# Transformer layer: two attention branches, gated merge, convolutional feed-forward network

A Trainium2 kernel in Tile, and a series of changes to it. Each change is traced through the code, then its result is given.

The kernel keeps float32 accuracy by splitting operands into a high and a low F32R part and issuing three matmuls per product; the large projections run as seven-product block multiplications. Weights stream in units through the sync queue, are split ahead of use, and feed matmuls into "mm" PSUM banks, which Scalar and Vector empty. Attention work (row loads, normalisation, transposes, scores, softmax, values) is put on a timeline by `plan` and traced at high priority among the matmuls of the projection units, while feed-forward post-processing waits in `queue`. Staging tiles come from tagged pools such as "s" (56 slots), "t", "u" and "p", and intermediate rows and heads pass through DRAM tiles. Tile derives the semaphores from reads and writes, and `keep_in_program_order` pins chosen instructions to code order.

## The inputs

The reference program's inputs, by name, type and shape:

~~~text
x: float32 [1, 512, 2048]
norm_mix: float32 [1, 2048]
w_in: float32 [1, 2048, 8704]
a_q_norm: float32 [1, 128]
a_k_norm: float32 [1, 128]
a_sink: float32 [1, 8]
b_q_norm: float32 [1, 128]
b_k_norm: float32 [1, 128]
b_rpb: float32 [1, 8, 15, 31]
w_branch_a: float32 [1, 1024, 2048]
w_branch_b: float32 [1, 1024, 2048]
w_out: float32 [1, 2048, 2048]
norm_ffn: float32 [1, 2048]
w_up: float32 [1, 2048, 11264]
conv_w: float32 [1, 3, 11264]
conv_b: float32 [1, 11264]
w_down: float32 [1, 5632, 2048]
~~~

## The kernel

This version passes the check below. Parts that the changes do not touch are left out, as marked.

~~~python
import math
from collections import deque
from contextlib import ExitStack
from functools import partial
import concourse.bass as bass
import concourse.tile as tile
from concourse import mybir
from concourse.masks import make_identity
from concourse._compat import with_exitstack
F32 = mybir.dt.float32
F32R = mybir.dt.float32r
AF = mybir.ActivationFunctionType
ALU = mybir.AluOpType
AX = mybir.AxisListType
PSUM = bass.MemoryType.PSUM
P = 128
D = 2048
S = 512
NT = S // P
KD = D // P
D_FF = 5632
HD = 128
EPS = 1e-6
ISQ = 1.0 / math.sqrt(HD)
KEPT = (("gffn", 16), ("conv_w", 264), ("conv_b", 88))
SMALLS = (("gqb", 1), ("gkb", 1), ("sink", 8), ("gqa", 128), ("gka", 128),
          ("cos", 256), ("sin", 256), ("mask_a", 384))
N_SLOTS, N_EXTRA, N_P, N_TR, N_QR, AHEAD = 56, 8, 8, 4, 7, 400
FILL, EDGE, WARM = 124, 120, 8
FIRST_HEAD, BETWEEN_HEADS, AHEAD_OF_ROWS = 24, 9.5, 5
READY = (2, 4, 6, 9, 12, 15, 16, 16)
LOADS = 1, 2, 3, 5, 6, 7, 8, 9
FORMS = 2, 0, 1, 4, 3, 6, 5
LAST_ORDER = 0, 5, 3, 4, 2, 6, 1
SPLITS_0 = {(0, 0): (3, 4), (0, 1): (5,), (0, 2): (6, 0), (0, 4): (1,), (0, 5): (2,),
            (1, 0): (3,), (1, 1): (4,), (1, 2): (5,), (1, 3): (6,)}
SPLITS = 3, 4, 5, 7, 8, 9, 10, 11
AHEAD_OF_SPLITS = 5, 6, 7, 9, 10, 11, 12
C_QA, C_KVA, C_QB, C_KB, C_VB, C_GA, C_GB = 0, 1024, 1536, 2560, 3584, 4608, 6656
# ... lines 40 to 46 left out
):
    nc = tc.nc
    pool = lambda name, bufs, **kw: ctx.enter_context(tc.tile_pool(name=name, bufs=bufs, **kw))
# ... lines 50 to 53 left out
    pool("edge", 1, side="right").tile([P, EDGE], F32, tag="edge", name="edge")
    opened = {name: ExitStack() for name in ("inner", "loads", "rest")}
    def open_(stack, name, **kw):
        return opened[stack].enter_context(
            tc.tile_pool(name=name, bufs=1, reuse_waits="tile", **kw))
# ... lines 59 to 67 left out
    def slot(dt=F32):
        return big.tile([P, S], dt, tag="s", name="s", bufs=N_SLOTS)
    def sums_slot(j):
        if j >= N_EXTRA // 4:
            return slot(F32R)
        return extra.tile([P, S], F32R, tag="e", name="e", bufs=N_EXTRA)
    def scratch():
        return tmp["p"].tile([P, S], F32, tag="t", name="t", bufs=tmp["n"])
    def bank(tag):
        banks[tag].rotate(-1)
        bufs = 4 if tag == "mm" else N_TR
        return banks[tag][-1].tile([P, S], F32, tag=tag, name=tag, bufs=bufs)
    def dma(dst, src):
        tc.keep_in_program_order(nc.sync.dma_start(dst, src))
    def mm(o, l, r, start, stop):
        return nc.tensor.matmul(
            o, l, r, start=start, stop=stop, skip_group_check=True).ins
    gmix = const.tile([P, KD], F32, tag="gmix", name="gmix")
    nc.scalar.dma_start(gmix, norm_mix)
    warm = const.tile([P, 1], F32, tag="warm", name="warm")
    nc.vector.memset(warm, 0.0)
    nc.scalar.activation(warm, warm, AF.Square)
    ident = const.tile([P, P], F32, tag="ident", name="ident")
    make_identity(nc, ident)
    mhalf = const.tile([P, 16], F32, tag="mhalf", name="mhalf")
    nc.gpsimd.memset(mhalf, -0.5)
    ones = const.tile([P, P], F32, tag="ones", name="ones")
    nc.gpsimd.memset(ones, 1.0)
    idle = bank("mm")
    for _ in range(WARM):
        nc.tensor.matmul(idle[:, :P], ones, ones, start=True, stop=True)
    nsink = const.tile([P, 8], F32, tag="nsink", name="nsink")
    n_kept = sum(width for _, width in KEPT)
    smalls = const.tile([P, n_kept], F32, tag="smalls", name="smalls")
    fill.tile([P, FILL], F32, tag="fill", name="fill")
    part = {}
    def parts_of(held, names):
        at = 0
        for name, width in names:
            part[name] = held[:, at:at + width]
            at += width
# ... lines 109 to 111 left out
    def load_masks():
        masks = att["rows"].tile([P, 1184], F32, tag="masks", name="masks")
        dma(masks[:, :small_in.shape[1] - n_kept], small_in[:, n_kept:])
        parts_of(masks, SMALLS)
        for name in ("cos", "sin"):
            part[name] = part[name].rearrange("p (t f) -> p t f", t=NT)
        nc.vector.tensor_scalar(nsink, part["sink"], -1.0, None, op0=ALU.mult)
        nc.vector.tensor_scalar(part["gqb"], part["gqb"], ISQ, None, op0=ALU.mult)
        nc.vector.tensor_scalar(part["gqa"], part["gqa"], -1.0, None, op0=ALU.mult)
    steps, units, queue = [], [], deque()
    at = {"load": 0, "sums": 0, "prep": 0, "use": 0}
    keep = tc.keep_in_program_order
    def step(layout, w, cols, acts, evac, k0=0, nk=KD, before=None, pre=None, post=None):
        steps.append(partial(run_step, layout, nk, acts, evac, before, pre, post))
        for k in range(k0, k0 + nk, 2):
            rows = w[k * P:(k + 2) * P]
            units.append(Tiles(
                [rows[:, c:c + n].rearrange("(b p) n -> p b n", p=P) for c, n in cols], len(units)))
    def ready(phase, d):
        while at[phase] < len(units) and at[phase] <= min(at["use"] + d, ffn["limit"]):
            at[phase] += 1
            yield units[at[phase] - 1]
    def load_units(d):
        for u in ready("load", d):
            u.load()
    def prep_to(n, hooks=((), (), ()), **kw):
        for i in range(at["prep"], min(n, ffn["limit"]) + 1):
            load_units(i - at["use"])
            units[i].prep(*hooks, **kw)
            hooks = (), (), ()
            at["prep"] += 1
        run_all(*hooks)
    def run_all(*hooks):
        for works in hooks:
            for work in works:
                work()
# ... lines 148 to 163 left out
    def next_unit():
        u = units[at["use"]]
        at["use"] += 1
        return u
    def run_queued(n):
        with tc.high_priority(offset=AHEAD):
            for _ in range(min(n, len(queue))):
                queue.popleft()()
    timeline, clock = [], {"slot": 0}
    def plan(slot, work, *args):
        timeline.append((slot, len(timeline), partial(work, *args)))
    def run_planned(until):
        timeline.sort()
        with tc.high_priority(offset=AHEAD):
            while timeline and timeline[0][0] <= until:
                timeline.pop(0)[2]()
    def behind_unit():
        return tc.issue_after(last["pe"])
    def run_step(layout, nk, acts, evac, before, pre, post):
# ... lines 183 to 186 left out
        for kb in range(nk // kpb):
# ... lines 188 to 192 left out
            for o in range(outs):
# ... lines 194 to 196 left out
                for a in range(kpb):
# ... lines 198 to 202 left out
                    else:
                        lh, ll, rh, rl = ah[:, c], al[:, c], hi[:, a], lo[:, a]
                    mm(ps[o], lh, rh, k == 0, False)
                    mm(ps[o], lh, rl, False, False)
                    last["pe"] = mm(ps[o], ll, rh, False, k == nk - 1)
                if kb == nk // kpb - 1:
                    with tc.high_priority(offset=2 * AHEAD if timeline else 0):
                        evac(o, ps[o])
        if post:
            post()
    last = {}
    def split(src, alloc=slot, g=None):
        hi, lo = alloc(F32R), alloc(F32R)
        if g is None:
            nc.scalar.copy(hi, src)
            nc.vector.tensor_tensor(lo, src, hi.bitcast(F32), ALU.subtract)
        else:
            last["act"] = nc.scalar.activation(hi, src, AF.Copy, scale=g).ins
            last["dve"] = nc.vector.scalar_tensor_tensor(
                lo, src, g, hi.bitcast(F32), op0=ALU.mult, op1=ALU.subtract).ins
        return hi, lo
    def rs_from(ss, n, count, by, eps):
        nc.vector.tensor_scalar(ss, ss, by / count, eps, op0=ALU.mult, op1=ALU.add)
        nc.gpsimd.tensor_tensor(ss, ss, mhalf[:, :n], ALU.pow)
    def square_sum(name, k, src):
        if k == 0:
            sq = sums[name] = (
                slot() if name == "m" else tmp["p"].tile([P, S], F32, tag="sq", name="sq", bufs=1))
# ... lines 231 to 235 left out
    def row_factor(name):
# ... lines 237 to 241 left out
        rs = const.tile([P, NT], F32, tag="rs" + name, name="rs")
        nc.vector.tensor_scalar(rs, b[:, :NT], 1.0 / D, EPS, op0=ALU.mult, op1=ALU.add)
        if name == "m":
            for by in (1, HD):
                rows["eps", by] = const.tile([P, NT], F32, tag=f"eps{by}", name="eps")
                nc.vector.tensor_scalar(rows["eps", by], rs, by * EPS, None, op0=ALU.mult)
        nc.gpsimd.tensor_tensor(rs, rs, mhalf[:, :NT], ALU.pow)
        def spread():
# ... lines 250 to 255 left out
            row = const.tile([P, S], F32, tag="row", name="row")
# ... lines 257 to 261 left out
    def load_xT(n):
        for k in range(len(xt), len(xt) + n):
            xt.append(slot() if k < KD - 2 else scratch())
            dma(xt[k], x_t[k * P:(k + 1) * P])
# ... lines 266 to 286 left out
    def load_row(src, queue=nc.sync):
        raw = att["rows"].tile([P, 4, HD], F32, tag="qr", name="qr", bufs=N_QR)
        keep(queue.dma_start(raw.rearrange("p h d -> p (h d)"), src))
        return raw
    def head_square(raw, nh, t, sums, by, eps):
        sq = scratch().rearrange("p (h d) -> p h d", d=HD)
        rs = sums[:, t, :nh]
        for h in range(nh):
            nc.scalar.activation(sq[:, h], raw[:, h], AF.Square, accum_out=rs[:, h:h + 1])
        rs_from(rs, nh, HD, by, eps)
    def head_norm(raw, nh, t, sums):
        nc.vector.tensor_tensor(
            raw[:, :nh], raw[:, :nh],
            sums[:, t, :nh].unsqueeze(2).to_broadcast([P, nh, HD]), ALU.mult)
    def rotary(raw, nh, g, t):
        nc.vector.tensor_tensor(
            raw[:, :nh], raw[:, :nh], g.unsqueeze(1).to_broadcast([P, nh, HD]), ALU.mult)
# ... lines 304 to 311 left out
        nc.vector.tensor_tensor(r4[:, :, 1], a[:, :, 1], b[:, :, 0], ALU.add)
    def heads_T(tiles, h, g=None, grid=False):
        b = bank("tr")
        bv = b.rearrange("p (c r) -> p r c", r=8)
        for t in range(NT):
            o = bv[:, 2 * t:2 * t + 2] if grid else b[:, t * P:(t + 1) * P]
            with behind_unit():
                nc.tensor.transpose(o, tiles[t][:, h], ident)
        return split(b, g=g)
    class Rows:
        def __init__(self, src, nh, first, every, g=None, on_row=None, scaled=False, queue=nc.sync):
            self.src, self.nh, self.g, self.on_row, self.scaled = src, nh, g, on_row, scaled
            self.queue = queue
            self.tiles, self.loaded = [None] * NT, [None] * NT
            self.sums = small.tile([P, NT, 4], F32, tag="rq", name="rq", bufs=5)
            for t in range(NT):
                plan(first + every * t - AHEAD_OF_ROWS, self.load, t)
                plan(first + every * t, self.work, t)
        def load(self, t):
            self.loaded[t] = load_row(self.src[:, t], self.queue)
        def work(self, t):
            raw, nh = self.loaded[t], self.nh
            if self.on_row:
                self.on_row(t, raw)
            by = HD if self.scaled else 1
            head_square(raw, nh, t, self.sums, by,
                        EPS if self.g is None else rows["eps", by][:, t:t + 1])
            if not self.scaled:
                head_norm(raw, nh, t, self.sums)
            if self.g is not None:
                rotary(raw, nh, part[self.g], t)
            self.tiles[t] = raw
    def split_rows(vh, vl, src, rs):
        nc.scalar.activation(vh, src, AF.Copy, scale=rs)
        nc.vector.scalar_tensor_tensor(
            vl, src, rs, vh.bitcast(F32), op0=ALU.mult, op1=ALU.subtract)
    dram = pool("dram", 1, space=bass.MemoryType.DRAM)
    out_a = [dram.tile([P, S], F32, name=f"out_a{h}") for h in range(8)]
    out_b = [dram.tile([P, S], F32, name=f"out_b{h}") for h in range(8)]
    raw_v = [dram.tile([P, 2, S], F32, name=f"raw_v{p}") for p in range(4)]
    raw_a = [dram.tile([P, NT, S], F32, name=f"raw_a{i}") for i in range(3)]
    raw_b = [dram.tile([P, NT, S], F32, name=f"raw_b{p}") for p in range(4)]
    def project_v(half, **kw):
        def evac(m, ps):
            if m % 2 == 0:
                held["v"] = quad("u")
            nc.scalar.copy(held["v"][:, m % 2], ps)
            if m % 2:
                nc.gpsimd.dma_start(raw_v[2 * half + m // 2], held["v"])
        step("f", w_in, [(C_VB + half * S, S)], hT, evac, **kw)
    def project_b(pair, **kw):
        def evac(t, ps):
            o = scratch()
            nc.scalar.activation(o, ps, AF.Copy, scale=rows["rs"][:, t:t + 1])
            nc.scalar.dma_start(raw_b[pair][:, t], o)
        step("t", w_in, [(C_QB + pair * 256, 256), (C_KB + pair * 256, 256)], hT, evac,
             **kw)
    def heads_b(pair):
        first = FIRST_HEAD + BETWEEN_HEADS * (8 + 2 * pair)
        r = Rows(raw_b[pair], 4, first - 15, 2, queue=nc.gpsimd)
        q, k, v, held_v = [None] * 2, [None] * 2, [None] * 2, [None] * 2
        def load_v(h):
            held_v[h] = load_row(raw_v[pair][:, h], nc.gpsimd)
        def head_v(h):
            vt = att["rows"].tile([P, S + 64], F32, tag="v", name="v", bufs=2)
            nc.vector.tensor_tensor(
                vt[:, :S].rearrange("p (c r) -> p c r", r=8),
                held_v[h].rearrange("p h d -> p (h d)").rearrange("p (r c) -> p c r", r=8),
                rows["m"].rearrange("p (r c) -> p c r", r=8), ALU.mult)
            nc.scalar.copy(vt[:, S:], vt[:, :64])
            held_v[h] = vt
        def head_v_T(h):
            b = bank("tr")
            for i in range(4):
                k0 = (S - 64, 64, 192, 320)[i]
                with behind_unit():
                    nc.tensor.transpose(
                        b[:, i * P:(i + 1) * P], held_v[h][:, k0:k0 + P], ident)
            v[h] = split(b)
        def head(dst, i, h, g):
            dst[i] = heads_T(r.tiles, h, part[g], grid=True)
        for i in range(2):
            at_v = first + (-10, -2)[i]
            plan(at_v - AHEAD_OF_ROWS - 4, load_v, i)
            plan(at_v - 3, head_v, i)
            plan(at_v, head_v_T, i)
            plan(first + (-6, -2)[i], head, q, i, i, "gqb")
            plan(first + (-4, 0)[i], head, k, i, 2 + i, "gkb")
            head_b(pair * 2 + i, first + BETWEEN_HEADS * i, q, k, v, i)
    def heads_a():
        vh, vl = [], []
        def row_v(t, raw):
            if t % 2 == 0:
                vh.append(slot(F32R))
                vl.append(slot(F32R))
            half = slice((t % 2) * 256, (t % 2) * 256 + 256)
            split_rows(vh[-1][:, half], vl[-1][:, half],
                       raw[:, 2:].rearrange("p h d -> p (h d)"), rows["rs"][:, t:t + 1])
        def head(r, dst, h):
            dst[h] = heads_T(r.tiles, h)
        kv, k = Rows(raw_a[0], 2, 0, 2, "gka", on_row=row_v), [None] * 2
        for h in range(2):
            plan(12 + 2 * h, head, kv, k, h)
        for half in range(2):
            first = FIRST_HEAD + BETWEEN_HEADS * 4 * half
            r = Rows(raw_a[1 + half], 4, (8, 40)[half], 3, "gqa", scaled=True)
            q = [None] * 4
            for i in range(4):
                plan(first - 5 + 3 * i, head, r, q, i)
                head_a(half * 4 + i, first + BETWEEN_HEADS * i, q, k, (vh, vl), r.sums, i)
    BANDS = tuple(
        (max(0, j - 1) * P, (min(4, j + 2) - max(0, j - 1)) * P, 0, S, 0) for j in range(4))
    WINDOWS = (0, 256, 0, 192, 64), (64, 256, 0, S, 0), (192, 256, 0, S, 0), (256, 256, 64, S, 0)
    BAND_CHUNKS = tuple(
        (max(0, i - 1), 1, [i * P - BANDS[j][0] for j in range(max(0, i - 1), min(4, i + 2))])
        for i in range(4))
    WINDOW_CHUNKS = (0, 3, (0, P)), (0, 1, (P, 0)), (1, 1, (P, 0)), (2, 1, (P, 0))
    BAND_GROUPS, WINDOW_GROUPS = ((0, 3), (1,), (2,)), ((0, 1), (2, 3))
    class Head:
        def __init__(self, dst, at, q, k, v_at, add_bias, spans, chunks, groups, sink=None, grid=False):
            self.dst, self.q, self.k, self.v_at, self.add_bias = dst, q, k, v_at, add_bias
            self.spans, self.chunks, self.groups = spans, chunks, groups
            self.sink, self.grid, self.p, self.live, self.b = sink, grid, [], [], {}
            for n in range(2):
                plan(at + 1.5 * n, self.scores, 2 * n)
            at += BETWEEN_HEADS + 0.75
            for n in range(len(groups)):
                plan(at + 2.5 * n, self.turn, n)
                plan(at + 2.5 * n + 4, self.values, n)
        def small(self, name):
            return small.tile([P, 4], F32, tag=name, name=name)
        def scores(self, first):
            if first == 0:
                self.nm, self.sm = self.small("nm"), self.small("sm")
            q, k = self.q(), self.k()
            for j in (first, first + 1):
                k0, n, start, end, place = self.spans[j]
                end = min(n, end)
                b = bank("tr")
                qh, ql = q[0][:, j * P:(j + 1) * P], q[1][:, j * P:(j + 1) * P]
                kh, kl = k[0][:, k0:k0 + n], k[1][:, k0:k0 + n]
                with behind_unit():
                    mm(b[:, :n], qh, kh, True, False)
                    mm(b[:, :n], qh, kl, False, False)
                    mm(b[:, :n], ql, kh, False, True)
                s = att["p"].tile([P, 384], F32, tag="p", name="p", bufs=N_P)
                p = s[:, place:place + end - start]
                self.add_bias(j, k0 + start, end - start, b[:, start:end], p, self.nm[:, j:j + 1])
                if end - start < n:
                    gap = (0, place) if place else (end - start, n)
                    nc.gpsimd.memset(s[:, gap[0]:gap[1]], 0.0)
                self.p.append(s)
                self.live.append(p)
            nm = self.nm
            for j in (first, first + 1):
                p = self.live[j]
                nc.scalar.activation(
                    p, p, AF.Exp, bias=nm[:, j:j + 1], scale=-1.0,
                    accum_out=self.sm[:, j:j + 1])
            if first == 2:
                if self.sink is not None:
                    es = self.small("es")
                    nc.scalar.activation(
                        es, nm, AF.Exp, bias=part["sink"][:, self.sink:self.sink + 1])
                    nc.vector.tensor_tensor(self.sm, self.sm, es, ALU.add)
                rc = self.small("rc")
                nc.vector.reciprocal(rc, self.sm)
                for j, p in enumerate(self.live):
                    nc.scalar.activation(p, p, AF.Copy, scale=rc[:, j:j + 1])
        def turn(self, n):
# ... lines 482 to 489 left out
            ph, pl = (
                att["heads"].tile([P, S], F32R, tag=tag, name=tag, bufs=2) for tag in ("ph", "pl"))
# ... lines 492 to 494 left out
        def values(self, n):
# ... lines 496 to 511 left out
            res = att["heads"].tile([P, S], F32, tag="o", name="o", bufs=2)
# ... lines 513 to 518 left out
    def head_b(h, at, q, k, v, i):
        held_bias = {}
        def load_bias():
            held_bias["b"] = att["heads"].tile([P, 640], F32, tag="bias", name="bias", bufs=2)
            dma(held_bias["b"], bias_b[:, h * 640:(h + 1) * 640])
        def add_bias(j, k0, n, ps, s, least):
            off = (0, 192, 192, 448)[j]
            nc.vector.tensor_tensor_reduce(
                s, ps, held_bias["b"][:, off:off + n], scale=-1.0, scalar=3e38,
                op0=ALU.add, op1=ALU.min, accum_out=least)
        plan(at - 6, load_bias)
        Head(out_b[h], at, lambda: q[i], lambda: k[i],
             lambda c: (v[i][0][:, c * P:(c + 1) * P], v[i][1][:, c * P:(c + 1) * P]),
             add_bias, WINDOWS, WINDOW_CHUNKS, WINDOW_GROUPS, grid=True)
    def head_a(h, at, q, k, v, scale, i):
        g = h // 4
        def add_bias(j, k0, n, ps, s, least):
            off = k0 - j * P + P
            nc.vector.tensor_tensor_reduce(
                s, ps, part["mask_a"][:, off:off + n], scale=scale[:, j, i:i + 1],
                scalar=nsink[:, h:h + 1], op0=ALU.add, op1=ALU.min, accum_out=least)
        def v_at(kt):
            c = (kt % 2) * 256 + g * P
            return v[0][kt // 2][:, c:c + P], v[1][kt // 2][:, c:c + P]
        Head(out_a[h], at, lambda: q[i], lambda: k[g], v_at, add_bias,
             BANDS, BAND_CHUNKS, BAND_GROUPS, sink=h)
    early, under_way, windows = deque(), deque(), []
    class Product:
        def __init__(self, w, first, kept, turn):
            self.w, self.first, self.turn = w, first, turn
            self.kept = dram.tile([P, 4, 256], F32, name=f"sums{first}") if kept else None
            self.made = self.ahead = False
        def load(self):
# ... lines 552 to 557 left out
            else:
                dma(f[:, 2:4], self.w[:, 0])
        def sums(self):
            if self.ahead:
                return []
            f = self.f
            add = lambda *args: keep(nc.vector.tensor_tensor(*args, ALU.add))
            return [
                lambda: add(f[:, 4:2:-1], f[:, 1:3],
                            f[:, 3].unsqueeze(1).to_broadcast([P, 2, 256])),
                lambda: add(f[:, 6], f[:, 3], f[:, 1]),
                lambda: add(f[:, 5], f[:, 6], f[:, 0])]
# ... lines 570 to 590 left out
        def prep(self, *hooks):
            forms = []
            for b, (tag, n) in enumerate((("a", 4), ("b", 3))):
                run_all(hooks[b])
                at = 28 if self.turn and b else 16
                hi, lo = (
                    ffn[tag].tile(
# ... lines 598 to 607 left out
    def load_tile():
        return ffn["f"].tile(
            [P, ffn["width"], 256], F32, tag="f", name="f", bufs=ffn["bufs"])
# ... lines 611 to 622 left out
    def quad(tag):
        return ffn["q"].tile([P, 2, S], F32, tag=tag, name=tag, bufs=2)
# ... lines 625 to 633 left out
    def forms(src):
# ... lines 635 to 641 left out
        return [(o[:, :256], o[:, 256:]) for o in res]
    def products(w, pairs, acts, evac, before=None, after=None, kept=(), total=None, layout="f", final=None):
        n, ps = len(pairs), []
        def product(u, i, f):
            (wh, wl), (ah, al) = u.parts[f], acts[i][f]
            for m in range(2):
                o, s = ps[f][:, m * 256:(m + 1) * 256], slice(m * P, (m + 1) * P)
                lh, ll, rh, rl = (
                    (wh[:, s], wl[:, s], ah, al) if layout == "f" else
                    (ah[:, s], al[:, s], wh, wl))
                mm(o, lh, rh, i == m == 0, False)
                mm(o, lh, rl, False, False)
                last["pe"] = mm(o, ll, rh, False, i == n - 1 and m == 1)
        def run():
            for i in range(n):
                if before:
                    before(i)
                u = next_unit()
                order = (0, 1, 2, 3, 5, 6, 4) if i == n - 1 else range(7)
                if not final or i < n - 2:
                    for f in order:
                        if i == 0:
                            ps.append(bank("mm"))
                        product(u, i, f)
                elif i == n - 2:
                    for f in LAST_ORDER:
                        product(u, i, f)
                        product(units[-1], i + 1, f)
                    combine_last(ps, total, final)
                if final and i == n - 3:
                    units[-1].prep_alone()
                advance(*(combine(ps, evac, total) if i == n - 1 and not final else ()))
                run_queued(1)
                if after:
                    after(i)
        steps.append(run)
        for i in range(n):
            u = Product(w[pairs[i]], len(units), i in kept, i == 0)
            units.append(u)
            if i in kept:
                early.append(u)
    class Tiles:
        at = 0, 32
        def __init__(self, w, first):
            self.w, self.first = w, first
        def load(self, pieces=1):
            self.f = load_tile()[:, :4]
            view, c = self.f.rearrange("p (b c) n -> p b (c n)", b=2), 0
            for w in self.w:
                n = w.shape[-1]
                if pieces == 1:
                    dma(view[:, :, c:c + n], w)
                else:
                    for b, d, e in ((0, 0, 256), (0, 256, 512), (1, 0, 512)):
                        dma(view[:, b, d:e], w[:, b, d:e])
                c += n
        def sums(self):
            return []
        def prep(self, *hooks, pieces=1):
            hi, lo = (
                ffn["a"].tile(
# ... lines 703 to 716 left out
    class TilesByHalves(Tiles):
        at = 16, 16
    def tiles_by_halves(w, pairs, acts, evac, before=None, after=None):
        n = len(pairs)
        def run():
# ... lines 722 to 743 left out
        for i in range(n):
            units.append(TilesByHalves([w[pairs[i]]], len(units)))
    def combine(ps, evac, total=None):
        q1, q2, q4, q5, q7, q6, q3 = [p.rearrange("p (m n) -> p m n", m=2) for p in ps]
        v = lambda: scratch().rearrange("p (m n) -> p m n", m=2)
# ... lines 749 to 751 left out
        four = low[:, :, right] if total is None else v()
        def one():
            keep(nc.scalar.copy(p1, q1))
            add(top[:, :, left], q2, p1, ALU.add)
            keep(nc.scalar.copy(four, q5))
            if total is None:
                keep(nc.scalar.copy(low[:, :, left], q4))
            else:
                a, b = total
                add(low[:, :, left], q4, b[:, :, left], ALU.subtract)
                add(top[:, :, left], top[:, :, left], a[:, :, left], ALU.add)
                add(low[:, :, right], four, b[:, :, right], ALU.subtract)
                add(four, four, a[:, :, right], ALU.add)
        def two():
            add(v2, p1, q6, ALU.subtract)
            add(p1, v2, four, ALU.add)
            add(top[:, :, right], q3, p1, ALU.add)
            if total is not None:
                evac(0, top)
            keep(nc.vector.scalar_tensor_tensor(
                v2, q7, -1.0, v2, op0=ALU.mult, op1=ALU.subtract))
        def three():
            both = low.rearrange("p m (t n) -> p m t n", t=2)
            for m in (slice(0, 2),) if total is None else (slice(0, 1), slice(1, 2)):
                add(both[:, m], v2[:, m].unsqueeze(2).to_broadcast([P, m.stop - m.start, 2, 256]),
                    both[:, m], ALU.subtract)
            evac(top, low) if total is None else evac(1, low)
# ... lines 779 to 804 left out
    def begin_rows():
        opened["loads"].close()
        ffn["f"], ffn["bufs"], ffn["width"] = open_("rest", "f2", side="right"), 3, 4
        ffn["ahead"], ffn["limit"] = 3, stage_ends[1]
        att["tmp"] = open_("rest", "tmp2", side="right")
        att["rows"] = open_("rest", "rows", side="right")
        load_masks()
        prep_to(at["use"] + 1)
        load_units(2)
        plan(FIRST_HEAD - 6, lambda: keep(nc.scalar.activation(warm, warm, AF.Exp)))
        heads_a()
        for pair in range(4):
            heads_b(pair)
        run_planned(-1)
    def begin_attention():
        opened["inner"].close()
        del ffn["q"], ffn["b"]
# ... lines 822 to 826 left out
    def end_attention():
        run_planned(math.inf)
        opened["rest"].close()
        again = lambda name, **kw: ctx.enter_context(
            tc.tile_pool(name=name, bufs=1, reuse_waits="tile", **kw))
# ... lines 832 to 834 left out
        ffn["b"] = again("wb3")
        tmp["p"], tmp["n"] = again("tmp3", side="right"), 3
        del banks["tr"]
        banks["mm"] = deque([first_banks] * 4 + [again("pmm3", space=PSUM)] * 4)
        load_units(2)
    ra, merged, oa, ob, hf, held = {}, [None] * KD, [], [], {}, {}
    gate_a, gate_b = (
        [dram.tile([P, 2, S], F32, name=f"gate_{n}{j}") for j in range(KD // 2)] for n in "ab")
    def before_gates(kb):
        if kb == 1:
            rows["m"] = row_factor("m")
        if kb == 3:
            rows["rs"], rows["m"] = rows["m"]()
        form_h(kb)
    def form_h(j):
# ... lines 850 to 864 left out
        hf[j] = ([half(0, left), half(1, left), both(1, left), both(0, right),
                   both(1, right), both(0, left), half(1, right)])
    def load_parts(src):
        hi, lo = slot(F32R), slot(F32R)
        dma(lo.bitcast(F32), src)
        return hi, lo
    def split_parts(hi, lo):
        raw = lo.bitcast(F32)
        nc.scalar.copy(hi, raw)
        nc.vector.tensor_tensor(lo, raw, hi.bitcast(F32), ALU.subtract)
    def gate_products(blk, **kw):
        dst, c = (gate_a, gate_b)[blk // 4], C_GA + blk * 512
        def evac(*halves):
            def row_factor_on(u):
                keep(nc.vector.tensor_tensor(
                    u, u, rows["m"].unsqueeze(1).to_broadcast([P, 2, S]), ALU.mult))
            def store():
                for i, u in enumerate(halves):
                    keep(nc.scalar.activation(u, u, AF.Sigmoid))
                    nc.gpsimd.dma_start(dst[2 * (blk % 4) + i], u)
            queue.extend((wait, wait, partial(row_factor_on, halves[0]),
                          partial(row_factor_on, halves[1]), store))
        products(columns(c), range(KD // 2), hf, evac, **kw)
    def columns(c):
        return w_in[:, c:c + 512].rearrange("(d b p) (h n) -> d p b h n", b=2, p=P, h=2)
    def row_products(i, c, **kw):
        def evac(*halves):
            for h, u in enumerate(halves):
                dst = raw_a[i][:, :, h * 256:(h + 1) * 256].rearrange("p (t m) n -> p m t n", m=2)
                src = u.rearrange("p m (t n) -> p m t n", t=2)
                for m in range(2):
                    nc.gpsimd.dma_start(dst[:, m], src[:, m])
        products(columns(c), range(KD // 2), hf, evac, layout="t", **kw)
    def parts_behind(src, dst, first):
        def before(kb):
            n = 2 * (kb - first)
            if 0 <= n < 8:
                dst.extend(load_parts(o) for o in src[n:n + 2])
            for parts in dst[max(0, n - 2):max(0, n)]:
                split_parts(*parts)
        return before
    def branch_a(blk):
        def before(kb):
            if kb == 1:
                for m in range(4 * blk, 4 * blk + 4):
                    ra[m] = slot()
                    nc.gpsimd.dma_start(ra[m], gate_a[m // 2][:, m % 2])
            if blk == 3 and kb == 2:
                end_attention()
            if blk == 3:
                parts_behind(out_b, ob, 0)(kb)
        def evac(o, ps):
            m = 4 * blk + o
            nc.vector.tensor_tensor(ra[m], ps, ra[m], ALU.mult)
        step("f", w_branch_a, [(blk * 512, 512)], oa, evac, nk=8, before=before)
    def branch_b(blk):
        def before(kb):
            if blk == 0:
                parts_behind(out_b, ob, 0)(kb + 4)
            if kb == 1:
                for j in range(2):
                    held[j] = quad("a")
                    nc.gpsimd.dma_start(held[j], gate_b[2 * blk + j])
        def evac(o, ps):
            m = 4 * blk + o
            s, r = held[o // 2][:, o % 2], ra[m]
            nc.vector.tensor_tensor(s, ps, s, ALU.mult)
            nc.vector.tensor_tensor(r, r, s, ALU.add)
            merged[m] = split(r)
        step("f", w_branch_b, [(blk * 512, 512)], ob, evac, nk=8, before=before)
    project_v(0, pre=first_loads, before=split_hT)
    project_v(1, before=before_gates)
    for blk in range(8):
        gate_products(blk)
    for i, c in enumerate((C_KVA, C_QA, C_QA + 512)):
        row_products(i, c, after=(
            lambda u: begin_rows() if u == 7 else None) if i == 2 else None)
    stage_ends.append(len(units) - 1)
    windows.append((20, len(units) - 12, 3))
    for pair in range(4):
        project_b(pair, pre=begin_attention if pair == 0 else None,
                  before=parts_behind(out_a, oa, 2) if pair == 3 else None)
    for blk in range(4):
        branch_a(blk)
    stage_ends.append(len(units) - 2)
    windows.append((len(units) - 2, len(units) + 50, 2))
    for blk in range(4):
        branch_b(blk)
    x2, h2, scaled = [None] * KD, {}, {}
    total = [dram.tile([P, 2, S], F32, name=f"total{j}") for j in range(KD // 2)]
    def scale_pair(j):
        scaled[j] = quad("a")
        for i in range(2):
            m = 2 * j + i
            nc.scalar.activation(scaled[j][:, i], x2[m], AF.Copy, scale=gffn[:, m:m + 1])
    def form_pair(j):
        if j not in scaled:
            scale_pair(j)
        h2[j] = forms(scaled.pop(j))
    def project_out(n):
        def pre():
            for m in range(4 * n, 4 * n + 4):
                x2[m] = slot()
                dma(x2[m], x_t[m * P:(m + 1) * P])
        def before(kb):
            if n == 1 and kb in (2, 5):
                form_pair(0 if kb == 2 else 1)
            if n == 2 and kb == 3:
                scale_pair(2)
                scale_pair(3)
            if n == 3 and kb in (2, 4, 6):
                form_pair({2: 2, 4: 3, 6: 4}[kb])
        def evac(o, ps):
            m = 4 * n + o
            nc.vector.tensor_tensor(x2[m], ps, x2[m], ALU.add)
            nc.gpsimd.dma_start(total[m // 2][:, m % 2], x2[m])
            square_sum("f", m, x2[m])
# ... lines 982 to 985 left out
    act = [dram.tile([P, 8, 256], F32, name=f"act{j}") for j in range(pairs_ff)]
    def scale(u):
        keep(nc.vector.tensor_tensor(
            u, u, rows["f"].unsqueeze(1).to_broadcast([P, 2, S]), ALU.mult))
    class Conv:
        def __init__(self, u, idx):
            self.u, self.idx = u, idx
        def middle(self):
            u, self.o, first = self.u, quad("o"), quad("a")
            for m in range(2):
                i = self.idx + m
                keep(nc.scalar.activation(
                    self.o[:, m], u[:, m], AF.Identity, bias=cb[:, i:i + 1], scale=cw[:, i, 1:2]))
                keep(nc.scalar.activation(first[:, m], u[:, m], AF.Copy, scale=cw[:, i, 0:1]))
            keep(nc.gpsimd.dma_start(
                self.o[:, :, 1:], first[:, :, :S - 1], accum_op=ALU.add))
        def last(self):
            third = quad("a")
            for m in range(2):
                keep(nc.scalar.activation(
                    third[:, m], self.u[:, m], AF.Copy, scale=cw[:, self.idx + m, 2:3]))
            keep(nc.gpsimd.dma_start(
                self.o[:, :, :S - 1], third[:, :, 1:], accum_op=ALU.add))
    parts = [range(7), range(7, 14), range(14, pairs_ff)]
    acts = [[], [], []]
    wait = lambda: None
    unfinished = deque([wait, wait, wait])
    FORM_OF = 0, 7, 1, 6, 4, 3, 5, 2
    VALUES, SUMS = (0, 2), (4, 6)
# ... lines 1015 to 1038 left out
    def up(s):
        def evac(gate, val):
            g, v = Conv(gate, 2 * s), Conv(val, 44 + 2 * s)
            made = []
            def silu():
                keep(nc.scalar.activation(g.o, g.o, AF.Silu))
            def out_part():
                keep(nc.vector.tensor_tensor(v.o, g.o, v.o, ALU.mult))
                made.extend(form_sums(v.o))
                keep(nc.gpsimd.dma_start(act[s][:, :4], made[0]))
            def store():
                for o, x in ((4, made[1]), (6, made[2])):
                    keep(nc.scalar.dma_start(act[s][:, o:o + x.shape[1]], x))
            one, two, three = (unfinished.popleft() for _ in range(3))
            queue.extend((
                wait, lambda: (one(), scale(gate)), two,
                lambda: (three(), g.middle(), scale(val)), v.middle, wait, g.last, v.last))
            unfinished.extend((silu, out_part, store))
        def before(i):
            if s == 0 and i in (0, 2, 4):
                form_pair(5 + i // 2)
            if s == 0 and i == 4:
                rows["f"] = row_factor("f")
            if s == 0 and i == 7:
                rows["f"] = rows["f"]()[1]
            if s == pairs_ff - 1:
                load_act(0, i - 1, VALUES)
                split_act(0, i - 5, 2)
# ... lines 1067 to 1070 left out
    def down(n, *run):
        part, pairs, held = run[0], [j for p in run for j in parts[p]], []
        class forms_at:
            def __getitem__(self, i):
                k = len(parts[part])
                return acts[run[i // k]][i % k][0] if len(run) > 1 and i < k else (
                    acts[run[-1]][i - (len(pairs) - len(parts[run[-1]]))][0])
        def before(i):
            if n == part == 0:
                load_act(0, i, SUMS)
            elif len(run) > 1 and i in LOADS:
                load_act(run[1], LOADS.index(i))
            if part == 0 and n == 1 and i == 1:
                queue.extend(unfinished)
            if run[-1] == 2 and i == len(pairs) - 4:
                for j in range(2):
                    held.append(quad("ao"[j]))
                    dma(held[j], total[2 * n + j])
        def after(i):
            if part == 0 and (n, i) in SPLITS_0:
                for j in SPLITS_0[n, i]:
                    split_act(0, j, 2)
            elif len(run) > 1 and i in SPLITS:
                split_act(run[1], SPLITS.index(i))
        def evac(*results):
            for j, r in enumerate(results):
                nc.gpsimd.dma_start(total[2 * n + j], r, accum_op=ALU.add)
        def evac_total(j, r, c=slice(0, 512)):
            for m in range(2):
                queue = (nc.sync, nc.scalar)[m] if n == 3 else nc.gpsimd
                row = (4 * n + 2 * j + m) * P
                queue.dma_start(out[row:row + P, c], r[:, m, c])
        def evac_plain(ps):
            res = quad("u"), quad("u")
            for m in range(4):
                keep(nc.scalar.copy(res[m // 2][:, m % 2], ps[m]))
            evac(*res)
# ... lines 1108 to 1122 left out
def kernel(**inputs):
# ... lines 1124 to 1130 left out
    half = HD // 2
    inv = (10000.0 ** (-np.arange(half) * (2.0 / HD))).astype(f)
    ang = (np.arange(S, dtype=f)[:, None] * inv[None, :]).astype(np.float64)
    tab = lambda v: np.ascontiguousarray(
        v.astype(f).reshape(NT, P, half).transpose(1, 0, 2))
    qi, ki = np.arange(P)[:, None], np.arange(384)[None, :] - P
    mask_a = np.where(np.abs(qi - ki) <= 128, 0.0, 1e30).astype(f)
    def col_mask(j, k0, n):
        qc = 16 * j + np.arange(P)[:, None] // 8
        kc = k0 + np.arange(n)[None, :]
        cs = np.clip(qc - 8, 0, 48)
        return (kc >= cs) & (kc < cs + 16)
    rq, cq = np.arange(P) % 8, np.arange(P) // 8
# ... lines 1144 to 1171 left out
    args = [nc.dram_tensor(n, v.shape, mybir.dt.from_np(v.dtype), kind="ExternalInput").ap()
            for n, v in arrays.items()]
    args.append(nc.dram_tensor("out_x", (D, S), F32, kind="ExternalOutput").ap())
# ... lines 1175 to 1179 left out
~~~

## The check

Each version is built for the chip and then run in the instruction-level simulator with its race detector on. The run must end, and the outputs must be finite and agree with the reference within bounds. A version can fail by a data race (a PSUM bank conflict among them), a semaphore race, a deadlock, NaN or inf, wrong values, a read of memory that it has not written, or a refusal by the build. The simulator fills memory that was never written with NaN and refuses most reads of bytes that still belong to an earlier tile. Tile gives a tile its slot at its first write; tiles of one tag take their slots in the order in which the code first writes them, while other ready work may be reordered; a deadlock over slots is found when the kernel is built.

## Change 1, to the kernel above

~~~diff
--- before.py
+++ after.py
@@ -291,8 +291,8 @@
     def head_square(raw, nh, t, sums, by, eps):
         sq = scratch().rearrange("p (h d) -> p h d", d=HD)
         rs = sums[:, t, :nh]
-        for h in range(nh):
-            nc.scalar.activation(sq[:, h], raw[:, h], AF.Square, accum_out=rs[:, h:h + 1])
+        nc.scalar.activation(sq[:, :nh], raw[:, :nh], AF.Square)
+        nc.vector.tensor_reduce(rs, sq[:, :nh], AX.X, ALU.add)
         rs_from(rs, nh, HD, by, eps)
     def head_norm(raw, nh, t, sums):
         nc.vector.tensor_tensor(
~~~

In `head_square` the per-head `Square` activations with `accum_out` become one `Square` over all `nh` heads, and a Vector `tensor_reduce` writes the sums into `rs`. Two things are to be checked: whether `tensor_reduce` over `AX.X` of `sq[:, :nh]` yields exactly one sum per head in `rs`, and whether the `scratch()` slot under `sq`, now last read by Vector, is always released for later "t" tiles.

`sq` is the scratch tile seen through `rearrange("p (h d) -> p h d", d=HD)`: 128 partitions, 4 heads, 128 columns per head. `sq[:, :nh]` keeps 2 or 4 heads, and `AX.X` names the innermost axis, the 128 columns. Each partition reduces along its own free dimension. That gives nh sums per partition, and `rs = sums[:, t, :nh]` has exactly nh columns. All of them are written before `rs_from(rs, nh, HD, by, eps)` reads them.

The tile under `sq` has two accessors, the `Square` and the `tensor_reduce` on the next line. The reduce needs the `Square` result and the "rq" tile behind `rs`. The first write of "rq" moves from Scalar to Vector but keeps its place in the code, so the order over its five slots is unchanged. Neither accessor is kept in program order, and both are traced before any later `scratch()` call. The reduce therefore waits on nothing behind it, and the "t" slot returns once Vector has read it.

Verdict: it passes the check.

Result: the version passed the check.

## Change 2, to the kernel above

~~~diff
--- before.py
+++ after.py
@@ -83,10 +83,9 @@
         return nc.tensor.matmul(
             o, l, r, start=start, stop=stop, skip_group_check=True).ins
     gmix = const.tile([P, KD], F32, tag="gmix", name="gmix")
-    nc.scalar.dma_start(gmix, norm_mix)
+    tc.keep_in_program_order(nc.scalar.dma_start(gmix, norm_mix))
     warm = const.tile([P, 1], F32, tag="warm", name="warm")
     nc.vector.memset(warm, 0.0)
-    nc.scalar.activation(warm, warm, AF.Square)
     ident = const.tile([P, P], F32, tag="ident", name="ident")
     make_identity(nc, ident)
     mhalf = const.tile([P, 16], F32, tag="mhalf", name="mhalf")
~~~

The `gmix` load on the scalar queue is put under `keep_in_program_order`, and the early `Square` activation on `warm` is removed. Two things are to be checked: whether `warm` is still written before the planned `AF.Exp` reads it, and whether the kept `gmix` load can take its place in program order without blocking what `gmix` or later kept instructions need.

`nc.vector.memset(warm, 0.0)` stays and is the first write of `warm`, so it also gives the tile its slot. "warm" names one tile only, so no other tile competes for that slot. The remaining reader is `keep(nc.scalar.activation(warm, warm, AF.Exp))`, planned at slot 18 from `begin_rows`, far behind the memset in code. Tile orders that read after the memset. The removed `Square` turned 0.0 into 0.0, and apart from `Exp` no printed line took its result, so `Exp` still reads a written, finite value.

The `gmix` load reads `norm_mix`, a kernel input, and makes the first write of a tile with a tag of its own. It therefore waits on no producer and on no slot holder, and can be issued at once at its place. The Trainium skill's DMA page puts any semaphore wait on the issuing sequencer before dispatch; this load has none to make, so later kept Scalar instructions are not held. Readers of `gmix` still depend on the completion of this one write.

Verdict: it passes the check.

Result: the version passed the check.

## Change 3, on top of change 1

~~~diff
--- before.py
+++ after.py
@@ -206,7 +206,7 @@
                     mm(ps[o], lh, rl, False, False)
                     last["pe"] = mm(ps[o], ll, rh, False, k == nk - 1)
                 if kb == nk // kpb - 1:
-                    with tc.high_priority(offset=2 * AHEAD if timeline else 0):
+                    with tc.high_priority(offset=AHEAD if timeline else 0):
                         evac(o, ps[o])
         if post:
             post()
~~~

In `run_step` the priority offset of `evac` while `timeline` is non-empty drops from `2 * AHEAD` to `AHEAD`, the offset that planned work uses. Two things are to be checked: whether the "mm" banks that `evac` empties are still freed without a circular wait on planned work, and whether the `scratch()` and `slot()` tiles `evac` writes can still get slots in code order.

`evac` in `project_b` reads `ps` with one Scalar activation into `o` and stores `o` to `raw_b`. It needs the last matmul of that bank, `rows["rs"]` and a "t" slot. Planned transposes and scores call `bank("tr")`, another tag, so they hold no "mm" bank. The offset adds no dependency: it only picks among instructions that are ready. Placing planned work first can delay an `evac`, but it cannot take away an input that `evac` already has, so no wait turns into a circle.

Slots are handed out per tag in the order in which the code first writes the tiles. `head_square` writes its scratch tile and is done with it inside its own call; `o` is written and stored on two adjacent lines. Both offsets leave those lines in the same code order, so each tile meets the same predecessors for its slot. In `branch_a` the `evac` takes no new tile, since `ra[m]` was loaded in `before`. Any instruction that could run before can still run, and Tile's semaphores guard whichever order is chosen.

Verdict: it passes the check.

Result: the version passed the check.

## Change 4, to the kernel above

This one passes the check and is taken as given; later changes start from it.

~~~diff
--- before.py
+++ after.py
@@ -117,7 +117,6 @@
             part[name] = part[name].rearrange("p (t f) -> p t f", t=NT)
         nc.vector.tensor_scalar(nsink, part["sink"], -1.0, None, op0=ALU.mult)
         nc.vector.tensor_scalar(part["gqb"], part["gqb"], ISQ, None, op0=ALU.mult)
-        nc.vector.tensor_scalar(part["gqa"], part["gqa"], -1.0, None, op0=ALU.mult)
     steps, units, queue = [], [], deque()
     at = {"load": 0, "sums": 0, "prep": 0, "use": 0}
     keep = tc.keep_in_program_order
@@ -361,7 +360,7 @@
         step("f", w_in, [(C_VB + half * S, S)], hT, evac, **kw)
     def project_b(pair, **kw):
         def evac(t, ps):
-            o = scratch()
+            o = slot()
             nc.scalar.activation(o, ps, AF.Copy, scale=rows["rs"][:, t:t + 1])
             nc.scalar.dma_start(raw_b[pair][:, t], o)
         step("t", w_in, [(C_QB + pair * 256, 256), (C_KB + pair * 256, 256)], hT, evac,
@@ -462,11 +461,15 @@
                     nc.gpsimd.memset(s[:, gap[0]:gap[1]], 0.0)
                 self.p.append(s)
                 self.live.append(p)
-            nm = self.nm
+            nm, two = self.nm, slice(first, first + 2)
+            if self.sink is not None:
+                nc.vector.tensor_scalar(
+                    nm[:, two], nm[:, two], -1.0, nsink[:, self.sink:self.sink + 1],
+                    op0=ALU.mult, op1=ALU.min)
             for j in (first, first + 1):
                 p = self.live[j]
                 nc.scalar.activation(
-                    p, p, AF.Exp, bias=nm[:, j:j + 1], scale=-1.0,
+                    p, p, AF.Exp, bias=nm[:, j:j + 1], scale=-1.0 if self.grid else 1.0,
                     accum_out=self.sm[:, j:j + 1])
             if first == 2:
                 if self.sink is not None:
@@ -532,11 +535,11 @@
              add_bias, WINDOWS, WINDOW_CHUNKS, WINDOW_GROUPS, grid=True)
     def head_a(h, at, q, k, v, scale, i):
         g = h // 4
-        def add_bias(j, k0, n, ps, s, least):
+        def add_bias(j, k0, n, ps, s, most):
             off = k0 - j * P + P
             nc.vector.tensor_tensor_reduce(
-                s, ps, part["mask_a"][:, off:off + n], scale=scale[:, j, i:i + 1],
-                scalar=nsink[:, h:h + 1], op0=ALU.add, op1=ALU.min, accum_out=least)
+                s, ps, part["mask_a"][:, off:off + n], scale=scale[:, j, i:i + 1], scalar=-3e38,
+                op0=ALU.add, op1=ALU.max, accum_out=most)
         def v_at(kt):
             c = (kt % 2) * 256 + g * P
             return v[0][kt // 2][:, c:c + P], v[1][kt // 2][:, c:c + P]
@@ -811,7 +814,6 @@
         load_masks()
         prep_to(at["use"] + 1)
         load_units(2)
-        plan(FIRST_HEAD - 6, lambda: keep(nc.scalar.activation(warm, warm, AF.Exp)))
         heads_a()
         for pair in range(4):
             heads_b(pair)
@@ -1134,7 +1136,7 @@
     tab = lambda v: np.ascontiguousarray(
         v.astype(f).reshape(NT, P, half).transpose(1, 0, 2))
     qi, ki = np.arange(P)[:, None], np.arange(384)[None, :] - P
-    mask_a = np.where(np.abs(qi - ki) <= 128, 0.0, 1e30).astype(f)
+    mask_a = np.where(np.abs(qi - ki) <= 128, 0.0, -1e30).astype(f)
     def col_mask(j, k0, n):
         qc = 16 * j + np.arange(P)[:, None] // 8
         kc = k0 + np.arange(n)[None, :]
~~~

## Change 5, on top of change 4

~~~diff
--- before.py
+++ after.py
@@ -117,6 +117,7 @@
             part[name] = part[name].rearrange("p (t f) -> p t f", t=NT)
         nc.vector.tensor_scalar(nsink, part["sink"], -1.0, None, op0=ALU.mult)
         nc.vector.tensor_scalar(part["gqb"], part["gqb"], ISQ, None, op0=ALU.mult)
+        nc.vector.tensor_scalar(part["gqa"], part["gqa"], -1.0, None, op0=ALU.mult)
     steps, units, queue = [], [], deque()
     at = {"load": 0, "sums": 0, "prep": 0, "use": 0}
     keep = tc.keep_in_program_order
~~~

`load_masks` again multiplies `part["gqa"]` by -1.0 in place. Two things are to be checked: whether the `gqa` that `rotary` applies gives `head_a` scores of the sign that `ALU.max`, `mask_a` and the `Exp` scale of 1.0 require, and whether the in-place write is ordered after the load of `masks` and before every `rotary` that reads `part["gqa"]`.

The queries of branch A pass through `Rows(raw_a[1 + half], 4, (8, 40)[half], 3, "gqa", scaled=True)`, and `rotary` multiplies them by `part["gqa"]`. The keys use "gka", which is not negated, so the matmuls now yield -s for every score s. The factor `scale[:, j, i:i + 1]` is a sum raised to -0.5 and is positive, so it does not restore the sign. `add_bias` adds 0.0 inside the band and -1e30 outside, and `ALU.max` takes the largest -s. `nm` becomes the smaller of minus that maximum and -sink, and `Exp` with scale 1.0 forms exp(-s + nm). The exponents stay at or below zero, but the largest weight goes to the smallest score, while `es` still uses the sink unnegated.

For the in-place write, `dma` fills `masks` earlier in `load_masks`, and `begin_rows` calls `load_masks()` before `heads_a()` plans any `rotary`. Tile orders load, multiply and reads on the same bytes, so the negated gain reaches every branch A query. The attention output is finite and belongs to another softmax.

Verdict: it gives wrong values.

Result: the version gave wrong values.

~~~text
output 0 (1, 512, 2048): relative error 1.121e+00 (under 2e-2 is asked for); farthest at (0, 332, 1281): -36.983612060546875 for 35.67626190185547
~~~

## Change 6, on top of change 4

~~~diff
--- before.py
+++ after.py
@@ -814,6 +814,7 @@
         load_masks()
         prep_to(at["use"] + 1)
         load_units(2)
+        plan(FIRST_HEAD - 6, lambda: nc.scalar.activation(warm, warm, AF.Exp))
         heads_a()
         for pair in range(4):
             heads_b(pair)
@@ -1053,8 +1054,9 @@
                     keep(nc.scalar.dma_start(act[s][:, o:o + x.shape[1]], x))
             one, two, three = (unfinished.popleft() for _ in range(3))
             queue.extend((
-                wait, lambda: (one(), scale(gate)), two,
-                lambda: (three(), g.middle(), scale(val)), v.middle, wait, g.last, v.last))
+                *[wait] * (s < pairs_ff - 1), lambda: (one(), scale(gate)), two,
+                lambda: (three(), g.middle(), scale(val)), v.middle, wait, g.last,
+                *[wait] * (s == pairs_ff - 2), v.last))
             unfinished.extend((silu, out_part, store))
         def before(i):
             if s == 0 and i in (0, 2, 4):
~~~

A planned `Exp` on `warm` is added without `keep`, and the `wait` entries that `up` puts in `queue` are rearranged for the last two values of `s`. Two things are to be checked: whether every `silu`, `out_part` and `store` still runs after the `Conv.last` that completes its `o`, and whether the shifted `v.last` leaves the `quad("a")` and `quad("o")` slots obtainable in code order.

`queue` is emptied by `popleft`, and `silu`, `out_part` and `store` run from entries of the next `up`, or from `queue.extend(unfinished)` in `down`. Both stand behind the earlier `v.last`, so each `o` is complete when they read it.

`h2` holds `KD // 2` = 8 pairs, so a product has eight units, each ending in `run_queued(1)`. For `s == pairs_ff - 2` nine entries are queued at unit 7, with `v.last` ninth. That unit pops at most one and units 0 to 6 of the next product pop seven, so `v.last` comes out no earlier than unit 7, after `advance(*(combine(` has traced the next `one`.

There `keep(nc.scalar.copy(four, q5))` makes the first write of `low`. `top` and `low` are taken to be "u" quads, as `res = quad("u"), quad("u")` is in `evac_plain`, and `quad` gives each tag `bufs=2`: the new `top` took the slot that `gate` left after `g.last`, and `val` holds the other. `val` is freed only by the kept Scalar activations in `v.last`, which program order puts behind this copy. The copy waits for `val`, `val` for `v.last`, and `v.last` for the copy. The "mm" banks that `combine` should empty stay held, so later matmuls stop too.

Verdict: it deadlocks.

Result: the version deadlocked.

~~~text
DeadlockException: Deadlock detected!
Tile u_23100 (needed by I-23109, InstTensorCopy from kernel.py::759) is waiting for a slot of tag 'u' (without tag= or offset=, a tile's tag is its name) of pool 'q3' (bufs=2); all of that tag's slots are held by u_22580, u_23099.
Tile mm_23125 (needed by I-23166, InstMatmult from kernel.py::83) is waiting for a slot of tag 'mm' (without tag= or offset=, a tile's tag is its name) of pool 'pmm3' (bufs=4); all of that tag's slots are held by mm_22619, mm_22626, mm_23123, mm_23124.
If the tiles on a line above must be live at the same time, raise bufs= for their tag or give some of them another tag.
  line 1179, in kernel: with tile.TileContext(nc, schedule_with_timeline_sim=True) as tc:
~~~

## Change 7, on top of change 4

~~~diff
--- before.py
+++ after.py
@@ -469,7 +469,7 @@
             for j in (first, first + 1):
                 p = self.live[j]
                 nc.scalar.activation(
-                    p, p, AF.Exp, bias=nm[:, j:j + 1], scale=-1.0 if self.grid else 1.0,
+                    p, p, AF.Exp, bias=nm[:, j:j + 1], scale=-1.0,
                     accum_out=self.sm[:, j:j + 1])
             if first == 2:
                 if self.sink is not None:
@@ -814,6 +814,7 @@
         load_masks()
         prep_to(at["use"] + 1)
         load_units(2)
+        plan(FIRST_HEAD - 6, lambda: nc.scalar.activation(warm, warm, AF.Exp))
         heads_a()
         for pair in range(4):
             heads_b(pair)
~~~

The `Exp` in `scores` takes `scale=-1.0` for both kinds of head, and a planned `Exp` on `warm` is added without `keep`. Two things are to be checked: whether the scores and masked entries in `p` that `head_a` writes have the sign that `scale=-1.0` and `nm` require, and whether `warm` is written before the added activation, wherever the scheduler places it.

For `head_a` the tile `p` holds scores with their own sign, because `load_masks` does not negate `gqa`, and `mask_a` puts -1e30 outside the band. In span 0 the keys are 0 to 255, so query row 0 has columns 129 to 255 outside, 127 entries near -1e30 times at most a positive factor. `ALU.max` starting from -3e38 is set by the entries inside, and `nm` becomes the smaller of minus that maximum and -sink, a moderate number. `Exp` now forms exp(-1.0 * p + nm). Outside the band that exponent is a huge positive number, so each such entry becomes inf in the first `Exp` of the first branch A head.

Inside the band the same scale also reverses the softmax, a second fault; inf appears in that very activation, before any value reaches an output comparison. `warm` is written by `nc.vector.memset(warm, 0.0)` near the top, and Tile orders the added activation after it wherever it is scheduled. No printed line reads `warm` afterwards, so that place holds. The scores are not finite.

Verdict: it produces NaN or inf.

Result: the version produced NaN or inf.

~~~text
NonfiniteError: dt.float32@p_6791_set:[[384, 128], [1, 256]]_acted has 8128 nonfinite elements, 24.8046875%
~~~

## Change 8, on top of change 4

~~~diff
--- before.py
+++ after.py
@@ -360,7 +360,7 @@
         step("f", w_in, [(C_VB + half * S, S)], hT, evac, **kw)
     def project_b(pair, **kw):
         def evac(t, ps):
-            o = slot()
+            o = scratch()
             nc.scalar.activation(o, ps, AF.Copy, scale=rows["rs"][:, t:t + 1])
             nc.scalar.dma_start(raw_b[pair][:, t], o)
         step("t", w_in, [(C_QB + pair * 256, 256), (C_KB + pair * 256, 256)], hT, evac,
~~~

The staging tile `o` in `project_b` is taken from `scratch()` in place of `slot()`. Two things are to be checked: whether the "t" tiles of `project_b` and of planned work such as `head_square` can take the `tmp["n"]` slots in code order without a deadlock, and whether each `o` stays held until its store to `raw_b` has read it.

In `project_b` the tile `o` is written by one Scalar activation and read by the `nc.scalar.dma_start` on the next line; neither is kept in program order. The printed competitor in planned work, `head_square`, takes one "t" tile and uses it up inside its own call. `evac` and planned work are traced as separate calls, so no `o` falls between the first and last access of a `head_square` tile. A "t" tile that waits for one of the `tmp["n"]` slots thus waits on accesses that stand earlier in code. The `raw` a planned row squares was loaded by an entry `AHEAD_OF_ROWS` = 5 slots in front. `o` needs only `ps`, `rows["rs"]` and its slot, so its wait looks back and the circle cannot close.

The release of `o` depends on every accessor, including the store to `raw_b[pair][:, t]`. The Trainium skill's DMA page makes the full semaphore increment the sign that a transfer is done, and Tile waits on it before another tile's first write takes the slot. The planned load of `raw_b` depends on that store through the DRAM tile.

Verdict: it passes the check.

Result: the version passed the check.

## Change 9, on top of change 4

~~~diff
--- before.py
+++ after.py
@@ -461,15 +461,11 @@
                     nc.gpsimd.memset(s[:, gap[0]:gap[1]], 0.0)
                 self.p.append(s)
                 self.live.append(p)
-            nm, two = self.nm, slice(first, first + 2)
-            if self.sink is not None:
-                nc.vector.tensor_scalar(
-                    nm[:, two], nm[:, two], -1.0, nsink[:, self.sink:self.sink + 1],
-                    op0=ALU.mult, op1=ALU.min)
+            nm = self.nm
             for j in (first, first + 1):
                 p = self.live[j]
                 nc.scalar.activation(
-                    p, p, AF.Exp, bias=nm[:, j:j + 1], scale=-1.0 if self.grid else 1.0,
+                    p, p, AF.Exp, bias=nm[:, j:j + 1], scale=-1.0,
                     accum_out=self.sm[:, j:j + 1])
             if first == 2:
                 if self.sink is not None:
@@ -814,6 +810,7 @@
         load_masks()
         prep_to(at["use"] + 1)
         load_units(2)
+        plan(FIRST_HEAD - 6, lambda: keep(nc.scalar.activation(warm, warm, AF.Exp)))
         heads_a()
         for pair in range(4):
             heads_b(pair)
~~~

The step that forms `nm` from -1.0 and `nsink` is removed, `Exp` takes `scale=-1.0` for both kinds of head, and the kept `Exp` on `warm` returns to the plan. Two things are to be checked: whether `head_a`'s scores, `mask_a` and `nm` have the signs this `Exp` needs, and whether the kept activation fits the program order of the other kept Scalar instructions.

`head_a` writes unnegated scores into `p`, since `load_masks` leaves `gqa` positive, and `mask_a` is -1e30 outside the band. `ALU.max` from -3e38 leaves the largest in-band score in `nm`, which now goes to `Exp` as it is. `Exp` forms exp(-1.0 * p + nm). In span 0, query row 0 sees keys 0 to 255, and columns 129 to 255 are outside. There -1.0 times about -1e30 is a huge positive exponent that a moderate `nm` cannot pull back, so the result is inf, in the first `Exp` of the first branch A head. The same entries make `accum_out` infinite.

The removed step is a second fault: `nm` has lost its minus sign and its bound by `nsink`. Inside the band the exponent is now the row's maximum minus the score, at or above zero, so with a wide spread of scores entries there overflow too. The masked entries overflow whatever in-band score `nm` holds, so the scale alone already gives inf at the first activation.

The kept `Exp` on `warm` reads what the `Square` at the top wrote, takes no slot and needs no result but that of earlier work on `warm`. It can be issued at its place among the kept Scalar instructions, so that place holds.

Verdict: it produces NaN or inf.

Result: the version produced NaN or inf.

~~~text
NonfiniteError: dt.float32@p_6791_set:[[384, 128], [1, 256]]_acted has 30218 nonfinite elements, 92.218017578125%
~~~

## Change 10, on top of change 4

~~~diff
--- before.py
+++ after.py
@@ -1136,7 +1136,7 @@
     tab = lambda v: np.ascontiguousarray(
         v.astype(f).reshape(NT, P, half).transpose(1, 0, 2))
     qi, ki = np.arange(P)[:, None], np.arange(384)[None, :] - P
-    mask_a = np.where(np.abs(qi - ki) <= 128, 0.0, -1e30).astype(f)
+    mask_a = np.where(np.abs(qi - ki) <= 128, 0.0, 1e30).astype(f)
     def col_mask(j, k0, n):
         qc = 16 * j + np.arange(P)[:, None] // 8
         kc = k0 + np.arange(n)[None, :]
~~~

The value of `mask_a` outside the band changes from -1e30 to 1e30. Two things are to be checked: whether entries outside the band come out of `Exp` as zero under the scale `head_a` uses, and whether the `ALU.max` that `add_bias` accumulates into `nm` is set by entries inside the band alone.

In `head_a` the mask is added to the score and the sum is scaled, and `Exp` runs with scale 1.0 and bias `nm`, because `grid` is false. Outside the band `p` is now a large positive constant: beside 1e30 an ordinary score vanishes in float32, so all such entries of a row are equal. `Exp` gives zero there only if `nm` does not cancel that constant.

`ALU.max` in `add_bias` runs over the whole span, so a row with any entry outside the band leaves the constant itself as its maximum. In span 1, 384 keys wide, every query row has 127 such entries. The step in `scores` takes the smaller of minus the constant and `nsink`, so `nm` is minus the constant. Entries outside then become exp(0) = 1, and entries inside become exp of about -1e30, which is 0. The sink term `es` is 0 as well, `self.sm` is 127, and each of these 127 keys gets weight 1/127. All numbers stay finite, but these queries average exactly those values of their span that the band should exclude.

Verdict: it gives wrong values.

Result: the version gave wrong values.

~~~text
output 0 (1, 512, 2048): relative error 8.972e-01 (under 2e-2 is asked for); farthest at (0, 125, 1417): 30.48695945739746 for -28.24063491821289
~~~
